# A change to a kernel

A Trainium2 kernel in raw Bass. Each change is traced through the code before it is run; then its result is given, and at the end why.

## The inputs

From the reference program:

~~~python
D_MODEL = 1024
BATCH = 1
SEQ = 256
DEPTH = 1
DEC_BATCH = 8
DEC_SEQ = 8
PAST_LEN = 2048
PAGE_SIZE = 128
D_CONF = D_MODEL
CONF_KERNEL = 31
D_SSM = D_MODEL
SSM_HEAD_DIM = 64
SSM_HEADS = D_SSM // SSM_HEAD_DIM
SSM_GROUPS = 2
SSM_HPG = SSM_HEADS // SSM_GROUPS
SSM_STATE = 128
SSM_CONV = 4
SSD_CHUNK = 128
XBC_DIM = D_SSM + 2 * SSM_GROUPS * SSM_STATE
D_MIX = D_CONF + D_SSM
IN_COLS = 2 * D_CONF + D_SSM + XBC_DIM + SSM_HEADS
MOE_GROUPS = 4
EXPERTS_PER_GROUP = 8
N_EXPERTS = MOE_GROUPS * EXPERTS_PER_GROUP
TOP_K_INNER = 2
D_EXPERT = D_MODEL // 2
EPS = 1e-6
kernel_name = 'hymba_conformer_ssd_hmoe_step'
~~~

The reference program's inputs, by name, type and shape:

~~~text
x_prompt: float32 [1, 256, 1024]
x_sample: float32 [8, 8, 1024]
state_conf_conv: float32 [1, 8, 30, 1024]
state_ssm_conv: float32 [1, 8, 3, 1536]
state_ssm: float32 [1, 8, 16, 64, 128]
ln_mix: float32 [1, 1024]
w_in: float32 [1, 1024, 4624]
conf_dw_w: float32 [1, 31, 1024]
conf_dw_b: float32 [1, 1024]
conf_ln_g: float32 [1, 1024]
conf_ln_b: float32 [1, 1024]
ssm_conv_w: float32 [1, 4, 1536]
ssm_conv_b: float32 [1, 1536]
ssm_dt_bias: float32 [1, 16]
ssm_a_log: float32 [1, 16]
ssm_d: float32 [1, 16]
ssm_norm_g: float32 [1, 1024]
w_out: float32 [1, 2048, 1024]
ln_ffn: float32 [1, 1024]
router_group_w: float32 [1, 1024, 4]
router_group_b: float32 [1, 4]
router_expert_w: float32 [1, 4, 1024, 8]
router_expert_b: float32 [1, 4, 8]
expert_w_gate: float32 [1, 32, 1024, 512]
expert_w_up: float32 [1, 32, 1024, 512]
expert_w_down: float32 [1, 32, 512, 1024]
ln_final: float32 [1024]
~~~

## The kernel

This version passes the check below. Parts that the changes do not touch are left out, as marked.

~~~python
from contextlib import ExitStack
import concourse.bass as bass
from concourse import mybir
ALU = mybir.AluOpType
ACT = mybir.ActivationFunctionType
AX = mybir.AxisListType
F32 = mybir.dt.float32
I32 = mybir.dt.int32
P = 128
D = 1024
KD = D // P
TP = 256
NB, TB = 8, 8
TS = NB * TB
T = TP + TS
TILES = [(0, 128), (128, 128), (256, 64)]
NC = D // P
# ... lines 18 to 20 left out
SH = SW - 1
H, HD, NS, G = 16, 64, 128, 2
XBC = D + 2 * G * NS
XC_N = XBC // P
C_UA, C_UB, C_Z, C_X, C_DT = 0, D, 2 * D, 3 * D, 3 * D + XBC
SEQ_W = HIST + TB
U_W = HIST + TP + NB * SEQ_W
XSEQ_W = SH + TB
X_W = SH + TP + NB * XSEQ_W
EPS = 1e-6
NE, EG, NG = 32, 8, 4
FE = 512
CAP = 64
# ... lines 34 to 36 left out
R = 6
UNIT = 4096
UNITS = ["ub0", "ua0", "ub1", "ua1", "x0", "x1", "x2", "z0", "z1", "o0", "o1", "o2", "o3"]
N_MIX = len(UNITS)
LATE = NE - 8
# ... lines 42 to 46 left out
EXPERT = expert_units()
E_AT = {unit: j for j, unit in enumerate(EXPERT)}
# ... lines 49 to 54 left out
        for c0 in (4 * half, 4 * half + 2):
# ... lines 56 to 112 left out
    for n, (name, _) in enumerate(JOBS):
# ... lines 114 to 131 left out
def moe_jobs():
    tokens = lambda i: [("tokens", (i, h), "xgt", 2 * i + h + 1) for h in range(2)]
    down = lambda i: [("down", 2 * i + j, "yo", 2 * i + j + 1) for j in range(2)]
# ... lines 135 to 146 left out
def build(nc, A, O):
    hn_dram = nc.dram_tensor("hn_scratch", (T, D), F32).ap()
    with ExitStack() as ctx:
# ... lines 150 to 152 left out
        def S(name):
            if name not in sems:
                sems[name] = ctx.enter_context(nc.semaphore("s_" + name))
            return sems[name]
        bank = [ctx.enter_context(nc.psum_tensor(f"bank{i}", [P, 512], F32)) for i in range(8)]
        ring = sb("ring", [P, R, UNIT])
        xv = sb("x_v_y", [P, 3 * D + 2 * NC * T])
        xtf, vy = xv[:, 0:3 * D], xv[:, 3 * D:]
        xt = xtf.rearrange("p (r d) -> p r d", r=3)
        ra = sb("region_a", [P, NC * U_W + KD * T])
        rb = sb("region_b", [P, XC_N * X_W])
        zz = sb("zz", [P, NC, T])
        xcx = sb("xcx", [P, XC_N * (T + SH + TS)])
# ... lines 166 to 170 left out
        zf, vf, xcf, yf = flat(zz), vy[:, 0:NC * T], xcx[:, 0:XC_N * T], vy[:, NC * T:]
        ident = sb("ident", [P, P])
        masks = sb("masks", [P, 5 * P])
        tri, later, before, ones = (masks[:, P * i:P * i + P] for i in range(4))
# ... lines 175 to 185 left out
        ssq = sb("ssq", [P, 8])
        rst = sb("rst", [P, 8])
# ... lines 188 to 192 left out
        u = ra[:, 0:NC * U_W].rearrange("p (c t) -> p c t", c=NC)
        u_seq = u[:, :, HIST + TP:].rearrange("p c (b w) -> p c b w", b=NB)
        ht = ra[:, NC * U_W:].rearrange("p (k t) -> p k t", k=KD)
        xb = rb[:, :].rearrange("p (c t) -> p c t", c=XC_N)
# ... lines 197 to 204 left out
        wdt = xtf[:, 2304:2304 + KD * H].rearrange("p (k h) -> p k h", k=KD)
        us_rows = xcf[0:HIST + TS, 0:D]
        dtr = yf[:, 0:T]
        xdt = [ring[:, 0, 2 * D:3 * D], rb[:, D:2 * D]]
        xdt2 = rb[:, 2 * D:2 * D + 512]
        bm = rb[:, 2560:3072].rearrange("p (b n) -> p b n", b=NB // 2)
        bt = [xtf[:, 2816:3072], rb[:, 3072:3328]]
        bt2 = rb[:, 3584:3712]
        cbm2 = rb[:, 3712:3776]
        cbm = [xsf[:, G * P * r:G * P * r + G * P].rearrange("p (g i) -> p g i", g=G) for r in range(2)]
        seg = [ra[:, H * P * r:H * P * r + H * P].rearrange("p (h i) -> p h i", h=H) for r in range(2)]
        seg2 = ra[:, 4096:4608].rearrange("p (h i) -> p h i", h=H // G)
        yob = ra[:, 4096:4608]
        h0t = [ra[:, D * i:D * i + D] for i in range(4)]
        smask = [ring[:, 5, H * P * r:H * P * r + H * P].rearrange("p (h i) -> p h i", h=H) for r in range(2)]
        smask2 = xtf[:, 2304:2816].rearrange("p (h i) -> p h i", h=H // G)
        xw = [ring[:, 4, D * r:D * r + D] for r in range(2)]
        xw2 = xtf[:, 2304:2816]
        cm = ring[:, 4, 2 * D:2 * D + G * 576].rearrange("p (g x) -> p g x", g=G)
        eb = ring[:, 0, 0:D].rearrange("p (c i) -> p c i", c=NC)
        hp = ring[:, 0, D:2 * D].rearrange("p (c n) -> p c n", c=NC)
        hpt = ring[:, 0, 2 * D:3 * D].rearrange("p (c n) -> p c n", c=NC)
        xcs = ring[:, 0, 3 * D + T:3 * D + T + 5 * P]
        lnr = ring[:, 0, 3 * D:3 * D + T]
        dtk2, dta2, eat, dte2 = (dt2[:, i, :] for i in range(4))
        ebd = sp[:, 0:2, :].rearrange("p a b -> p (a b)")[:, 0:TS].rearrange("p (c b) -> p c b", c=NC)
        h0 = [ring[:, (N_MIX + c // 4) % R, D * (c % 4):D * (c % 4) + D].rearrange("p (b n) -> p b n", b=NB)
              for c in range(NC)]
        vsq = yt
# ... lines 234 to 240 stand in the diff
        hidt_more = xcx[:, 4096:4352].rearrange("p (k s) -> p k s", k=4)
        own_half = [slice(CAP * b, CAP * b + CAP) for b in range(2)]
        sil = [ra[own_half[b], UNIT:UNIT + 512] for b in range(2)]
        hid = [ra[own_half[b], UNIT + 512:UNIT + 1024] for b in range(2)]
        yo = zf[:, D:2 * D]
        yo_more = [zf[0:CAP, 512:1024], zf[0:CAP, 2048:2560]]
        wr = zf[:, 2048:2048 + KD * 36].rearrange("p (k n) -> p k n", k=KD)
        rbias = zf[:, 2336:2372]
        gfin, gfin_few = ra[:, 0:D], ra[:, D:D + 512]
        y_rows, y_few, junk = (vy[:, D:3 * D].rearrange("p (r d) -> p r d", r=2), vy[:, 3 * D:3 * D + 512],
                               vy[:, 3 * D + 512:4 * D])
        at = [UNIT]
        def moe(n):
            at[0] += n
            assert at[0] <= NC * U_W + KD * T
            return ra[:, at[0] - n:at[0]]
# ... lines 257 to 261 left out
        og, sg4, t4 = (r3(moe(3 * NG)) for _ in range(3))
        le, o1, o2, s8, t8 = (r3(moe(3 * EG)) for _ in range(5))
        t32 = r3(moe(3 * NE))
        at[0] = UNIT + 1024
        cols = moe(3 * 16).rearrange("p (n r) -> p n r", r=3)
        val = moe(2 * 3 * 2 * NE).rearrange("p (o u c e) -> p o u c e", o=2, u=3, c=2)
        osel = zf[:, 0:2 * 3 * CAP].rearrange("p (o u s) -> p o u s", o=2, u=3)
        first = zf[:, 2048:2048 + 3 * P].rearrange("p (u s) -> p u s", u=3)
        first_off, first_at = (zf[:, 2048 + 3 * P + 6 * b:2048 + 3 * P + 6 * b + 6].rearrange("p (u j) -> p u j", u=3)
                               for b in range(2))
        slotno = moe(CAP)
# ... lines 273 to 278 left out
        gcur = [moe(1).bitcast(I32) for _ in range(2)]
        mcount = moe(1).bitcast(I32)
        wait_word = moe(6)
# ... lines 282 to 287 stand in the diff
            return bank[M[kind, at] % 3]
        def job_free(pe, kind, at):
            n = M[kind, at]
# ... lines 291 to 295 left out
        def toks(r):
            return slice(TILES[r][0], TILES[r][0] + TILES[r][1])
        def bc(ap, shape):
            return ap.to_broadcast(shape)
        def wait(eng, sem, value):
            if isinstance(value, int) and value <= 0:
                return
            eng.wait_ge(sem, value)
        def wait_apart(eng, sem, value):
            eng.wait_ge(S("ident"), 1)
            eng.wait_ge(sem, value)
# ... lines 307 to 313 left out
        def got(eng, *name):
            eng.wait_ge(filled, J[name] + 1)
# ... lines 316 to 319 left out
        def after_read(eng, *name):
            eng.wait_ge(*read_of(name))
        ring_in = [S(f"ring_in{s}") for s in range(R)]
        def landed(eng, unit):
            n = UNITS.index(unit)
# ... lines 325 to 341 stand in the diff
        w_in = A["w_in"][0].rearrange("(p k) c -> p k c", k=KD)
        w_out = A["w_out"][0].rearrange("(c p) n -> p c n", p=P)
        def expert_src(m, e):
            w = [A["expert_w_gate"], A["expert_w_up"], A["expert_w_down"]][m % 3]
            v = w[0, e] if isinstance(e, int) else w[0, bass.ds(e, 1)].rearrange("e a b -> (e a) b")
            return v.rearrange("(p k) f -> p (k f)", p=P)
        @block.sync
        def _(sp_):
            def load_x(r, sem):
                t0, n = TILES[r]
                src = A["x_prompt"][0, t0:t0 + n, :] if r < 2 else A["x_sample"].rearrange("b t d -> (b t) d")
                sp_.dma_start(xt[0:n, r, :], src).then_inc(sem, 16)
# ... lines 354 to 359 left out
            def slot_free(n):
                if n >= R:
                    old = UNITS[n - R]
                    if old == "o3":
                        sp_.wait_ge(filled, J[("outs",)] + 1)
                    elif old[0] == "o":
                        sp_.wait_ge(S("wo_used"), int(old[1]) + 1)
                    else:
                        sp_.wait_ge(filled, J[last[old]] + 1)
            def load_unit(n):
                kind, i = UNITS[n][:-1], int(UNITS[n][-1])
                if kind == "o":
                    dst, src = ring[:, n % R, :].rearrange("p (c n) -> p c n", c=4), w_out[:, 4 * i:4 * i + 4, :]
                else:
                    c0 = col[kind] + 512 * i
                    dst, src = ring[:, n % R, :].rearrange("p (k c) -> p k c", k=KD), w_in[:, :, c0:c0 + 512]
                if n == 0:
                    sp_.dma_start(dst[:, 0:KD // 2, :], src[:, 0:KD // 2, :]).then_inc(S("first_unit"), 16)
                    dst, src = dst[:, KD // 2:, :], src[:, KD // 2:, :]
                sp_.dma_start(dst, src).then_inc(ring_in[n % R], 16)
            n_o0 = UNITS.index("o0")
            for n in range(n_o0 + 1):
                slot_free(n)
                load_unit(n)
                if n == 1:
                    def ld(dst, src):
                        r0, n_rows = 0, dst.shape[0]
                        while r0 < n_rows:
                            n_ = next(m for m in (112, 16, 8, 4, 2, 1) if m <= n_rows - r0)
                            sp_.dma_start(dst[r0:r0 + n_, :], src[r0:r0 + n_, :]).then_inc(S("par_in"), 16)
# ... lines 390 to 393 left out
                        ld(pst[row:row + 1, :], A[name])
                    ld(sst[0:SW, :], A["ssm_conv_w"][0])
                    ld(sst[SW:SW + 1, :], A["ssm_conv_b"])
# ... lines 397 to 404 stand in the diff
                for c in range(4 * half, 4 * half + 4):
                    sp_.dma_start(h0[c], pair(A["state_ssm"], c)).then_inc(S(f"h0_in{half}"), 16)
            load_states(0)
# ... lines 408 to 422 left out
            load_expert(0)
            for c in range(NC):
                sp_.wait_ge(S("h0_new"), c + 1)
                sp_.dma_start(pair(O["new_ssm_sample"], c), h0[c]).then_inc(S(f"h0_out{c // 4}"), 16)
                if c == 1:
                    slot_free(N_MIX + 2)
                    load_expert(1)
                if c == 3:
                    sp_.wait_ge(S("h0_out0"), 64)
                    load_expert(2)
                if c == 4:
                    slot_free(N_MIX + 3)
                    load_expert(3)
            sp_.wait_ge(filled, J[("sts", NC - 1, 1)] + 1)
            load_x(2, S("x_again"))
# ... lines 438 to 457 stand in the diff
            sp_.wait_ge(S("gu_done"), 1)
            for j in (n_slot, n_slot + 1):
                load_half(j, 1, expert_in[j % n_slot])
            def place_free(j):
                m, e = EXPERT[j - n_slot]
                sp_.wait_ge(S("gu_done") if m < 2 else S("dn_done"), e + 1)
            for j in range(n_slot + 2, len(EXPERT)):
                m, e = EXPERT[j]
                if m == 2 or e < LATE:
                    place_free(j)
                    load_expert(j)
                elif m == 0:
                    for h in range(2):
                        for j_ in (j, j + 1):
                            if h == 0:
                                place_free(j_)
                            load_half(j_, h, S(f"late_half{e}") if h == 0 else expert_in[j_ % n_slot])
# ... lines 475 to 483 left out
            with sp_.If(over > CAP):
                sp_.wait_ge(S("dn_done"), NE)
                with sp_.Fori(0, MAXPASS - 1) as q:
                    with sp_.Fori(0, NE) as e:
                        sp_.wait_ge(S("sl_next"), q * NE + e + 1)
                        for m in range(3):
                            sp_.dma_start(ring[:, m, :], expert_src(m, e)).then_inc(S("sl_w"), 16)
# ... lines 491 to 501 left out
        def _(pool):
# ... lines 503 to 509 left out
            pool.memset(ssq[:, 7:8], EPS).then_inc(S("eps"), 1)
# ... lines 511 to 606 left out
            pool.dma_start(wr[:, :, 0:NG], A["router_group_w"][0].rearrange("(p k) n -> p k n", k=KD))\
                .then_inc(S("wr_in"), 16)
            for g in range(NG):
                pool.dma_start(wr[:, :, NG + EG * g:NG + EG * g + EG],
                               A["router_expert_w"][0, g].rearrange("(p k) n -> p k n", k=KD))\
# ... lines 612 to 616 left out
            pool.iota(slotno.rearrange("p (h j i) -> p h j i", h=2, i=2),
                      [[CAP // 2, 2], [1, CAP // 4], [CAP // 4, 2]], base=0,
                      channel_multiplier=0, allow_small_or_imprecise_dtypes=True)
            pool.iota(desc4, [[-1, NG]], base=NG, channel_multiplier=0, allow_small_or_imprecise_dtypes=True)
            pool.iota(desc8, [[-1, EG]], base=EG, channel_multiplier=0, allow_small_or_imprecise_dtypes=True)
            pool.iota(tokid, [[P, 3]], base=-int(BIG), channel_multiplier=1, allow_small_or_imprecise_dtypes=True)
            pool.iota(tokno, [[1, T]], base=0, channel_multiplier=0, allow_small_or_imprecise_dtypes=True)
# ... lines 624 to 631 stand in the diff
            for i in range(NE // 2):
                wait(pool, S("xg_T"), 2 * i)
                pool.indirect_dma_start(gat, None, hn_dram[:, :],
                                        bass.IndirectOffsetOnAxis(ap=gpair[:, i:i + 1], axis=0),
                                        bounds_check=T - 1, oob_is_err=False).then_inc(S("gath"), 16)
                if i == 0:
                    pool.memset(wait_word[:, 0:1], 0.0).then_inc(S("gath_begun"), 1)
# ... lines 639 to 641 left out
            with pool.If(over > CAP):
                pool.wait_ge(S("xg_T"), NE)
                pool.memset(gat[0:CAP, :], 0.0).then_inc(S("sl_next"), 1)
                with pool.Fori(0, MAXPASS - 1) as q:
                    pool.wait_ge(S("sl_idx"), q + 1)
                    carry_wait(2)
                    with pool.Fori(0, NE) as e:
# ... lines 649 to 652 left out
                        pool.indirect_dma_start(gat[0:CAP, :], None, hn_dram[:, :],
                                                bass.IndirectOffsetOnAxis(ap=gcur[0][0:CAP, 0:1], axis=0),
# ... lines 655 to 659 left out
        def _(pe):
            pe.wait_ge(S("ident"), 1)
            for r, (t0, n) in enumerate(TILES):
                pe.wait_ge(S("xn"), r + 1)
                for q in range(2):
                    pt = take(pe, "xt", r, q)
                    for k in range(4):
                        ins = pe.transpose(pt[:, P * k:P * k + n], xt[0:n, r, 4 * q + k:D:KD], ident[0:n, 0:n])
                    ins.then_inc(filled, 1)
            pe.wait_ge(*read_of(("xt", 2, 1)))
            def project(name, unit, c):
                pt = take(pe, *name)
                first = name == ("in", "b", 0)
                if first:
                    pe.wait_ge(S("first_unit"), 16)
                    w, m = ring[:, 0, :].rearrange("p (k c) -> p k c", k=KD)[:, :, 0:P], P
                else:
                    w, m = landed(pe, unit).rearrange("p (k c) -> p k c", k=KD)[:, :, P * c:P * c + P], P
                for k in range(KD):
                    if first and k == KD // 2:
# ... lines 680 to 899 left out
            for i in range(NB // 2):
                for b in STATE_ORDER[2 * i + 2:2 * i + 4]:
                    states_T(b)
                for g in range(G):
                    for j in range(2):
                        b = STATE_ORDER[2 * i + j]
                        after_read(pe, "h0T", b, g)
                        rows, c0 = TS * g + 32 * j, TS * b + 32 * j
# ... lines 908 to 927 left out
            def out_rows(c, r, q):
                w = landed(pe, f"o{c // 4}").rearrange("p (c n) -> p c n", c=4)[:, c % 4, 512 * q:512 * q + 512]
                mix = vv[:, c, toks(r)] if c < NC else yt[:, c - NC, toks(r)]
                dst = ob[2 * r + q][:, :] if r < 2 else ob[4][64 * q:64 * q + 64, :]
                return pe.matmul(dst, mix, w, start=c == 0, stop=c == 2 * NC - 1)
            for c in range(2 * NC - 4):
# ... lines 934 to 940 left out
                if c % 4 == 3:
                    ins.then_inc(S("wo_used"), 1)
# ... lines 943 to 960 left out
            def h2_T(r):
                n = TILES[r][1]
                pe.wait_ge(S("x2"), r + 1)
                for q in range(2):
                    pt = take(pe, "h2", r, q)
                    for k in range(4):
                        ins = pe.transpose(pt[:, P * k:P * k + n], xt[0:n, r, 4 * q + k:D:KD], ident[0:n, 0:n])
                    ins.then_inc(filled, 1)
            def logits(pt, r):
                t0, n = TILES[r]
                for k in range(KD):
                    if k % 4 == 0:
                        after_read(pe, "h2", r, k // 4)
                    ins = pe.matmul(pt[0:n, 36 * r:36 * r + 36], h2t[:, k, t0:t0 + n], wr[:, k, :],
                                    start=k == 0, stop=k == KD - 1)
# ... lines 976 to 989 left out
            def residual(r, halves=range(2)):
                n = TILES[r][1]
                pe.wait_ge(S("x2"), r + 1)
                for q in halves:
# ... lines 994 to 1001 stand in the diff
                k = TILES[r][1]
                return pe.matmul(pt[:, NE * to:NE * (to + n)].rearrange("p (a e) -> p a e", e=NE), m[0:k, :],
                                 bc(aa[0:k, r:r + 1, :], [k, n, NE]), **st)
# ... lines 1005 to 1010 left out
            residual(2)
            pe.wait_ge(S("first"), 1)
            pt = take(pe, "first")
            for r in range(3):
# ... lines 1015 to 1021 stand in the diff
                    for h in range(2):
                        ins = pe.matmul(pt[CAP * h:CAP * h + CAP, 0:2 * NE], osel[0:n, w, r, :],
# ... lines 1024 to 1029 left out
            pe.wait_ge(free["act"], len([1 for _, who in JOBS if who == "act"]))
            def tokens_T(i, h):
                to = job_free(pe, "tokens", (i, h))
                for k in range(4):
                    ins = pe.transpose(to[:, P * k:P * k + P], gat[:, 4 * h + k:D:KD], ident[:, :])
                ins.then_inc(S("xg_T"), 1)
            def tokens_T_more():
                for k in range(KD):
                    ins = pe.transpose(b_t[:, CAP * k:CAP * k + CAP], gat[0:CAP, k:D:KD], ident[0:CAP, 0:CAP])
# ... lines 1039 to 1041 left out
            def gate_up(to, x, wg, wu, first=False, late=None):
                for k in range(KD):
                    st = dict(start=k == 0, stop=k == KD - 1)
                    if first and k == 4:
                        pe.wait_ge(S("xgt"), 2)
# ... lines 1047 to 1054 stand in the diff
            def hidden_T(i):
                to = job_free(pe, "hidden", i)
                pe.wait_ge(S("hid"), 2 * i + 2)
                for k in range(4):
                    ins = pe.transpose(to[:, P * k:P * k + P], hid_pair[:, k:FE:4], ident[:, :])
                ins.then_inc(S("hid_T"), 1)
            def hidden_T_more():
                for k in range(4):
                    ins = pe.transpose(b_t[:, CAP * k:CAP * k + CAP], hid[0][:, k:FE:4], ident[0:CAP, 0:CAP])
                return ins
            def down(to, x, wd):
# ... lines 1066 to 1078 stand in the diff
                w_down = expert_landed(pe, 2, e)
                pe.wait_ge(S("hidt"), e // 2 + 1)
                down(job_free(pe, "down", e), hidt[:, :, own_half[e % 2]], w_down).then_inc(S("dn_done"), 1)
            def to_tile(rows, of, r, q, end=False):
                t0, n = TILES[r]
                dst = acc[2 * r + q][:, :] if r < 2 else acc[4][TS * q:TS * q + TS, :]
                return pe.matmul(dst, rows[:, t0:t0 + n], of[q][0:rows.shape[0], :], start=False, stop=end)
# ... lines 1086 to 1091 left out
            def combine(i, part):
                if part == 0:
                    pe.wait_ge(S("places"), i + 1)
                    pe.wait_ge(S("yo"), 2 * i + 2)
                ins = to_tokens(back[i % 2], yo_of, (PARTS[:3], PARTS[3:5], PARTS[5:])[part])
                if part == 2:
# ... lines 1098 to 1102 left out
            for i in range(NE // 2):
                for e in (2 * i, 2 * i + 1):
                    if i and e % 2:
                        combine(i - 1, 0)
# ... lines 1107 to 1113 stand in the diff
                    gate_up(to, xgt[:, :, own_half[e % 2]], gate, up, first=e == 0,
                            late=e if e >= LATE else None).then_inc(S("gu_done"), 1)
                more = i + 1 < NE // 2
# ... lines 1117 to 1132 left out
            down_half(job_free(pe, "down", NE - 1), hidt[:, :, own_half[1]], w_down, 0).then_inc(S("dn_half"), 1)
            pe.wait_ge(S("hidt"), NE // 2)
            down_half(job_bank("hidden", NE // 2 - 1), hidt[:, :, own_half[1]], w_down, 1).then_inc(S("dn_done"), 1)
            with pe.If(over > CAP):
                pe.wait_ge(S("yo"), NE)
                with pe.Fori(0, MAXPASS - 1) as q:
                    pe.wait_ge(S("sl_osel"), q + 1)
                    slot_values(b_gu).then_inc(S("sl_slots"), 1)
                    wait_apart(pe, S("sl_idx"), q + 1)
                    with pe.Fori(0, NE) as e:
                        n = q * NE + e
                        pe.wait_ge(S("sl_g"), 16 * (n + 1))
                        carry_wait()
# ... lines 1146 to 1156 stand in the diff
            pe.wait_ge(S("yo"), NE - 1)
            pe.wait_ge(S("yo_half"), 1)
            for r in range(2):
# ... lines 1160 to 1166 left out
        def _(act):
            act.dma_start(lnmix[:, :], A["ln_mix"].rearrange("a (p k) -> (a p) k", k=KD)).then_inc(S("mix_in"), 16)
            act.wait_ge(S("eps"), 1)
            act.activation(rst[:, 7:8], ssq[:, 7:8], ACT.Sqrt)
            for r, (t0, n) in enumerate(TILES):
                act.wait_ge(S(f"x_in{r}"), 16)
                act.activation(yf[0:n, D:2 * D], xt[0:n, r, :], ACT.Square, accum_out=ssq[0:n, r:r + 1])\
                    .then_inc(S("sq"), 1)
                act.wait_ge(S("sq"), r + 1)
                act.activation(rst[:, r:r + 1], ssq[:, r:r + 1], ACT.Sqrt, scale=1.0 / D, bias=ssq[:, 7:8])\
                    .then_inc(S("rt"), 1)
            act.wait_ge(S("rinv_in"), 1)
            act.activation(xt[0:TS, 2, :], xt[0:TS, 2, :], ACT.Copy, scale=rst[0:TS, 5:6]).then_inc(S("xn"), 1)
            act.wait_ge(ring_in[0], 16)
            ld = lambda dst, src: act.dma_start(dst, src).then_inc(S("ssm_in"), 16)
# ... lines 1182 to 1186 left out
            ld(lnffn[:, :], A["ln_ffn"].rearrange("a (p k) -> (a p) k", k=KD))
            def glu_parts(c0):
                for c in (c0, c0 + 1):
# ... lines 1190 to 1192 left out
                for c in (c0, c0 + 1):
                    pt = got(act, "in", "a", c)
                    wait(act, S("glu"), c - 1)
                    act.activation(uac[c % 2], pt[:, 0:T], ACT.Copy).then_inc(free["act"], 1)
            act.wait_ge(filled, J[("xt", 2, 1)] + 1)
# ... lines 1198 to 1201 left out
            act.activation(par[:, :, :], v[:, :, N_SPAR:], ACT.Copy).then_inc(S("par"), 1)
            act.wait_ge(S("consts"), 1)
            def state_cols(v, c0, n):
# ... lines 1205 to 1237 left out
            for c in range(XC_N):
                pt = got(act, "in", "x", c)
                act.activation(xb[:, c, SH:SH + TP], pt[:, 0:TP], ACT.Copy)
                act.activation(xs[:, c, :], pt[:, TP - SH:T], ACT.Copy).then_inc(free["act"], 1)
                if c == 3:
# ... lines 1243 to 1245 left out
                    act.activation(sp[:, 1, :], sp[:, 0, :], ACT.Exp, scale=-1.0).then_inc(S("dt_exp"), 1)
# ... lines 1247 to 1264 left out
            def quarters(name, dst):
                act.activation(dst, got(act, name)[:, 0:T], ACT.Copy, scale=1.0 / 32).then_inc(free["act"], 1)
# ... lines 1267 to 1298 left out
            act.activation(vsq, vv[:, :, :], ACT.Square).then_inc(S("vsq"), 1)
            z_tile(6, ACT.Copy)
# ... lines 1301 to 1304 left out
            act.activation(lnr, got(act, "var")[:, 0:T], ACT.Sqrt, scale=1.0 / D, bias=ssq[:, 7:8])\
                .then_inc(free["act"], 1)
            z_tile(7, ACT.Copy)
            for q in range(2):
                act.activation(yt[:, 4 * q:4 * q + 4, toks(0)], c4(got(act, "yd", 0, q)), ACT.Copy)\
                    .then_inc(free["act"], 1)
            for q in range(2):
                act.activation(hp[:, 4 * q:4 * q + 4, :], c4(got(act, "st", 0, q)), ACT.Copy).then_inc(free["act"], 1)
# ... lines 1313 to 1321 left out
            for q in range(2):
                act.activation(hpt[:, 4 * q:4 * q + 4, :], c4(got(act, "hpT", q)), ACT.Copy).then_inc(free["act"], 1)
# ... lines 1324 to 1326 left out
            def v_silu(c):
                act.activation(vv[:, c, :], vv[:, c, :], ACT.Silu, scale=par[:, c, R_LNG:R_LNG + 1],
# ... lines 1329 to 1331 left out
            for c, b in enumerate(STATE_ORDER):
# ... lines 1333 to 1335 left out
                act.activation(h0t[c % 4][:, 0:512], pt[:, :], ACT.Copy).then_inc(free["act"], 1)
# ... lines 1337 to 1339 left out
            act.activation(sq, yt[:, :, :], ACT.Square).then_inc(S("ysq"), 1)
            quarters("rms4", rs[:, 0, :])
            quarters("rms14", rs[:, 1, :])
            for g, name in enumerate(("rms", "rms1")):
                pt = got(act, name)
                act.activation(rs[:, g, :], pt[:, 0:T], ACT.Sqrt, scale=1.0 / (D // G), bias=ssq[:, 7:8])\
                    .then_inc(free["act"], 1)
            def square2(r):
                n = TILES[r][1]
                act.wait_ge(S("x2"), r + 1)
                act.activation(zf[0:n, 0:D], xt[0:n, r, :], ACT.Square, accum_out=ssq[0:n, r:r + 1])\
                    .then_inc(S("sq2"), 1)
                act.wait_ge(S("sq2"), r + 1)
                act.activation(rst[:, r:r + 1], ssq[:, r:r + 1], ACT.Sqrt, scale=1.0 / D, bias=ssq[:, 7:8])\
                    .then_inc(S("rt2"), 1)
# ... lines 1355 to 1367 stand in the diff
            act.activation(cols[:, M_E, :], cols[:, M_D, :], ACT.Exp).then_inc(S("e_exp"), 1)
            def silu(e):
                b = e % 2
                act.wait_ge(S("gu_done"), e + 1)
                wait(act, S("hid"), e - 1)
                act.activation(sil[b], job_bank("gate", e)[0:CAP, :], ACT.Silu).then_inc(S("sil"), 1)
            def rows_back(e):
                act.wait_ge(S("dn_done"), e + 1)
                pt = job_bank("down", e)
                for q in range(2):
                    ins = act.activation(yo[own_half[e % 2], 512 * q:512 * q + 512],
                                         pt[CAP * q:CAP * q + CAP, :], ACT.Copy)
                ins.then_inc(S("yo"), 1)
            for i in range(NE // 2):
# ... lines 1382 to 1385 left out
                act.activation(hidt, job_bank("hidden", i)[:, :].rearrange("p (k s) -> p k s", k=4), ACT.Copy)\
# ... lines 1387 to 1391 left out
            with act.If(over > CAP):
                with act.Fori(0, MAXPASS - 1) as q:
                    with act.Fori(0, NE) as e:
                        n = q * NE + e
                        act.wait_ge(S("sl_gu"), n + 1)
                        act.activation(sil[0], b_gu[0:CAP, :], ACT.Silu).then_inc(S("sl_sil"), 1)
                        act.wait_ge(S("sl_hT"), n + 1)
                        act.activation(hidt_more, b_t[:, 0:4 * CAP].rearrange("p (k s) -> p k s", k=4), ACT.Copy)\
                            .then_inc(S("sl_hidt"), 1)
            act.activation(ssq[:, 6:7], ssq[:, 7:8], ACT.Sqrt)
            def square3(m, i, to):
                act.wait_ge(S("summed"), i + 1)
                act.activation(junk, acc[m][:, :], ACT.Square, accum_out=to).then_inc(S("sq3"), 1)
                act.wait_ge(S("sq3"), i + 1)
            def part(to, of, rows):
                act.activation(to, of, ACT.Identity, scale=1.0 / D, bias=ssq[rows, 7:8]).then_inc(S("part3"), 1)
            def root(to, of, rest, n):
                act.wait_ge(S("part3"), n)
                act.activation(to, of, ACT.Sqrt, scale=1.0 / D, bias=rest).then_inc(S("rt3"), 1)
            square3(0, 0, ssq[:, 0:1])
            part(rst[:, 7:8], ssq[:, 0:1], slice(0, P))
            square3(2, 1, ssq[:, 1:2])
            part(ssq[:, 5:6], ssq[:, 1:2], slice(0, P))
            square3(1, 2, ssq[:, 3:4])
# ... lines 1416 to 1428 left out
        def _(dve):
# ... lines 1430 to 1455 left out
            dve.reciprocal(rst[:, 5:6], rst[:, 2:3]).then_inc(S("rinv_in"), 1)
# ... lines 1457 to 1459 left out
            def conv(src, dst, w, bias_row, taps, chunks, ready, sem, step, between=None):
                n = 0
                for c0 in range(0, chunks, 2):
# ... lines 1463 to 1465 left out
                    for k in range(taps):
                        for c in (c0, c0 + 1):
                            v, acc = src[:, c, k:k + TP], bank[6 + c % 2][:, 0:TP]
                            o = acc if k < taps - 1 else dst[:, c, 0:TP]
                            if k == 0:
                                wait(dve, sem, c - 1)
                                ins = dve.tensor_scalar(o, v, w[:, c, 0:1], w[:, c, bias_row:bias_row + 1],
                                                        ALU.mult, ALU.add)
                            else:
                                dve.wait_ge(step, n if k == taps - 1 and c > c0 else n - 1)
# ... lines 1476 to 1479 left out
                            else:
                                ins.then_inc(sem, 1)
# ... lines 1482 to 1643 left out
            def inverse(r):
                dve.wait_ge(S("rt2"), r + 1)
                dve.reciprocal(rst[:, 3 + r:4 + r], rst[:, r:r + 1]).then_inc(S("rinv"), 1)
# ... lines 1647 to 1702 left out
            tt_(first.rearrange("p u (j s) -> p u j s", j=2), bc(slotno.unsqueeze(1).unsqueeze(1), [P, 3, 2, CAP]),
                bc(first_at.unsqueeze(3), [P, 3, 2, CAP]), ALU.is_equal).then_inc(S("first"), 1)
# ... lines 1705 to 1717 left out
            tt_(val[:, :, :, 1, :], ee, bc(cols[:, M_W1:M_W2 + 1, :].unsqueeze(3), [P, 2, 3, NE]), ALU.mult)
            after_read(dve, "rank")
            link(dve.tensor_reduce(places_of, tee, AX.X, ALU.add))
# ... lines 1721 to 1726 stand in the diff
            after_read(dve, "first")
            link(dve.tensor_reduce(cols[:, M_T, 0:1], cnt, AX.X, ALU.max))
            dve.tensor_copy(mcount, cols[:, M_T, 0:1]).then_inc(S("count_ready"), 1)
# ... lines 1730 to 1733 left out
            def pair_values(pt):
                for j in range(2):
                    rows = slice(CAP * j, CAP * j + CAP)
# ... lines 1737 to 1739 left out
            def pair_indices(pt):
                for j in range(2):
                    rows = slice(CAP * j, CAP * j + CAP)
# ... lines 1743 to 1752 left out
            def tokens_more():
                return tt_(xgt_more, b_t[:, :].rearrange("p (k s) -> p k s", k=KD),
                           bc(lnffn[:, :].unsqueeze(2), [P, KD, CAP]), ALU.mult)
# ... lines 1756 to 1759 left out
            for i in range(NE // 2):
                wait(dve, S("hid_T"), i)
                for e in (2 * i, 2 * i + 1):
                    dve.wait_ge(S("sil"), e + 1)
                    tt_(hid[e % 2], sil[e % 2], job_bank("gate", e)[CAP:P, :], ALU.mult).then_inc(S("hid"), 1)
# ... lines 1765 to 1770 left out
            def half_back(pt, q):
                for h in range(2):
                    ins = dve.tensor_copy(yo[own_half[1], 512 * q + 256 * h:512 * q + 256 * h + 256],
                                          pt[CAP * h:CAP * h + CAP, 0:256])
# ... lines 1775 to 1782 left out
            half_back(job_bank("down", NE - 1), 0).then_inc(S("yo_half"), 1)
# ... lines 1784 to 1786 left out
            with dve.If(over > CAP):
                dve.wait_ge(S("added"), NE // 2 - 1)
                with dve.Fori(0, MAXPASS - 1) as q:
                    dve.wait_ge(S("sl_next"), q * NE + 1)
                    dve.tensor_scalar(places_of, places_of, -float(CAP), None, ALU.add).then_inc(S("sl_own"), 1)
# ... lines 1792 to 1794 left out
                    slot_indices(b_gu).then_inc(S("sl_idx"), 1)
                    wait_apart(dve, S("sl_idx"), q + 1)
                    with dve.Fori(0, NE) as e:
# ... lines 1798 to 1801 left out
                        tt_(hid[0], sil[0], b_gu[CAP:P, :], ALU.mult).then_inc(S("sl_hid"), 1)
                        places(0, gtok[:, bass.ds(e, 1)], wsl[:, bass.ds(e, 1)]).then_inc(S("sl_places"), 1)
                        dve.wait_ge(S("sl_places"), n + 1)
                        dve.wait_ge(S("sl_dn"), n + 1)
# ... lines 1806 to 1811 left out
            def scaled(dst, m, r, gain):
                stt(dst, acc[m][:, :], rst[:, 3 + r:4 + r], gain, ALU.mult, ALU.mult).then_inc(S("y_final"), 1)
# ... lines 1814 to 1833 left out
    arrays, ins, outs = {}, {}, {}
# ... lines 1835 to 1837 left out
        ins[name] = nc.dram_tensor(f"in_{name}", a.shape, mybir.dt.from_np(a.dtype), kind="ExternalInput").ap()
# ... lines 1839 to 1843 left out
~~~

## The check

Each version is built for the chip and then run in the instruction-level simulator with its race detector on. The run must end, and the outputs must be finite and agree with the reference within bounds. A version can fail by a data race, a semaphore race, a deadlock, NaN or inf, wrong values, a read of memory that it has not written, or a refusal by the build. The simulator fills memory that was never written with NaN and refuses most reads of bytes that still belong to an earlier tile. The race detector takes semaphore waits and drains, with what follows from them, as order. Queue order serves between TensorE's matmuls and transposes, except in the row-tile case below; on another engine it does not order a compute instruction's write after an earlier compute instruction's read, whatever the distance. It also counts as data races, when nothing orders them, two engines on one PSUM bank and 32-partition quadrant, reads included; two matmuls from different row tiles of one tiling mode into one bank and quadrant; and two Pool instructions in which different Q7 cores both read or both write the same 16 partitions, the cores being counted from each operand's start partition. A wait on an engine's compute instruction covers its earlier compute instructions. Most reads of SBUF or PSUM bytes last written under another tensor's name are refused, padding included.

## Change 1, to the kernel above

~~~diff
--- before.py
+++ after.py
@@ -234,7 +234,6 @@
         rs = ra[:, 0:2 * T].rearrange("p (g t) -> p g t", g=G)
         sq = rb[:, 0:NC * T].rearrange("p (c t) -> p c t", c=NC)
         h2t = ra[:, 0:KD * T].rearrange("p (k t) -> p k t", k=KD)
-        hn = vy[:, 0:3 * D].rearrange("p (r d) -> p r d", r=3)
         xgt = zf[:, 0:D].rearrange("p (k s) -> p k s", k=KD)
         xgt_more = zf[:, 0:512].rearrange("p (k s) -> p k s", k=KD)
         hidt = xcx[:, 4096:4608].rearrange("p (k s) -> p k s", k=4)
@@ -282,6 +281,7 @@
         tokno = moe(T)
         back = [masks[:, T * b:T * b + T] for b in range(2)]
         gat = moe(D)
+        hn = [zf[:, 0:D], zf[:, D:2 * D], gat]
         hid_pair = ra[:, UNIT + 512:UNIT + 1024]
         b_gu, b_t, b_dn = bank[0], bank[1], bank[2]
         def job_bank(kind, at):
@@ -325,17 +325,38 @@
             eng.wait_ge(ring_in[n % R], 16 * (n // R + 1))
             return ring[:, n % R, :]
         mix_slot = [ring[:, (N_MIX + m) % R, :] for m in range(R)]
-        e_slot = [xcx[:, 0:UNIT], mix_slot[2], mix_slot[0], mix_slot[3], rb[:, 0:UNIT], mix_slot[1], mix_slot[4],
-                  mix_slot[5], ra[:, 0:UNIT], vy[:, D:D + UNIT], xv[:, 0:UNIT]]
+        x_at, v_at, y_at = (lambda c0, n, o=o: xv[:, o + FE * c0:o + FE * (c0 + n)] for o in (0, 3 * D, 3 * D + NC * T))
+        ra_at = lambda c0, n: ra[:, FE * c0:FE * (c0 + n)]
+        whole = lambda t: [(t, 0, KD)]
+        e_slot = [whole(t) for t in (xcx[:, 0:UNIT], mix_slot[2], mix_slot[0], mix_slot[3], rb[:, 0:UNIT], mix_slot[1],
+                                     mix_slot[4])]
+        e_slot += [[(v_at(0, 5), 0, 5), (ra_at(5, 3), 5, 8)], whole(mix_slot[5]),
+                   [(y_at(0, 5), 0, 5), (ra_at(0, 3), 5, 8)], [(ra_at(3, 2), 0, 2), (x_at(0, 6), 2, 8)]]
         n_slot = len(e_slot)
         expert_in = [S(f"expert_in{s}") for s in range(n_slot)]
+        def pieces(j, a=0, b=KD):
+            return [(t[:, FE * (max(a, c0) - c0):FE * (min(b, c1) - c0)], max(a, c0), min(b, c1))
+                    for t, c0, c1 in e_slot[j % n_slot] if max(a, c0) < min(b, c1)]
+        def chunk_of(slot, c, c0=0, n=FE):
+            t, first_c, _ = next(part for part in slot if part[1] <= c < part[2])
+            return t[:, FE * (c - first_c) + c0:FE * (c - first_c) + c0 + n]
+        def own_parts(j):
+            m, e = EXPERT[j]
+            if j == n_slot - 1:
+                return [(0, 2), (2, 4), (4, KD)]
+            if j in (n_slot, n_slot + 1) or (m < 2 and e >= LATE):
+                return [(KD // 2, KD)]
+            return [(0, KD)]
+        landed_at = {}
+        for j in range(len(EXPERT)):
+            landed_at[j] = landed_at.get(j - n_slot, 0) + sum(len(pieces(j, a, b)) for a, b in own_parts(j))
+        def half_pieces(e):
+            return sum(len(pieces(E_AT[m, e], 0, KD // 2)) for m in range(2))
         def expert_landed(eng, m, e):
             j = E_AT[m, e]
-            if j == n_slot - 2:
-                eng.wait_ge(S("tenth_half"), 16)
             if j in (n_slot, n_slot + 1):
                 eng.wait_ge(S("first_halves"), 32)
-            eng.wait_ge(expert_in[j % n_slot], 16 * (j // n_slot + 1))
+            eng.wait_ge(expert_in[j % n_slot], 16 * landed_at[j])
             return e_slot[j % n_slot]
         ctx.enter_context(nc.allow_non_contiguous_dma(reason="small parameters and state rows"))
         block = ctx.enter_context(nc.Block())
@@ -397,8 +418,11 @@
                     ld(sstate, A["state_ssm_conv"][0].rearrange("b t c -> (b t) c"))
                     for h in range(2):
                         ld(cstate[h], A["state_conf_conv"][0, 4 * h:4 * h + 4].rearrange("b t c -> (b t) c"))
+            def load_part(j, a, b, sem):
+                for dst, c0, c1 in pieces(j, a, b):
+                    sp_.dma_start(dst, expert_src(*EXPERT[j])[:, FE * c0:FE * c1]).then_inc(sem, 16)
             def load_expert(j):
-                sp_.dma_start(e_slot[j % n_slot], expert_src(*EXPERT[j])).then_inc(expert_in[j % n_slot], 16)
+                load_part(j, 0, KD, expert_in[j % n_slot])
             pair = lambda t, c: t[0, :, 2 * c:2 * c + 2].rearrange("b h p n -> (h p) b n")
             def load_states(half):
                 slot_free(N_MIX + half)
@@ -438,20 +462,23 @@
             load_expert(4)
             sp_.wait_ge(S("h0_out1"), 64)
             load_expert(5)
-            for m in range(4, R):
-                slot_free(N_MIX + m)
-                load_expert(m + 2)
+            slot_free(N_MIX + 4)
+            load_expert(6)
+            sp_.wait_ge(S("wo_used"), 2)
+            load_expert(7)
+            slot_free(N_MIX + 5)
+            load_expert(8)
+            load_part(9, 0, 5, expert_in[9])
             sp_.wait_ge(filled, J[("lg2",)] + 1)
-            load_expert(n_slot - 3)
+            load_part(9, 5, KD, expert_in[9])
+            load_part(10, 0, 2, expert_in[10])
+            sp_.wait_ge(S("hn_out"), 48)
+            sp_.wait_ge(S("kept0"), 1)
+            load_part(10, 2, 4, expert_in[10])
+            sp_.wait_ge(S("kept"), 1)
+            load_part(10, 4, KD, expert_in[10])
             def load_half(j, h, sem):
-                part = slice(UNIT // 2 * h, UNIT // 2 * h + UNIT // 2)
-                sp_.dma_start(e_slot[j % n_slot][:, part], expert_src(*EXPERT[j])[:, part]).then_inc(sem, 16)
-            sp_.wait_ge(S("hn_out"), 48)
-            load_half(n_slot - 2, 0, S("tenth_half"))
-            sp_.wait_ge(S("gath_begun"), 1)
-            load_half(n_slot - 2, 1, expert_in[n_slot - 2])
-            sp_.wait_ge(S("kept"), 1)
-            load_expert(n_slot - 1)
+                load_part(j, KD // 2 * h, KD // 2 * h + KD // 2, sem)
             sp_.wait_ge(S("gu_half"), 1)
             for j in (n_slot, n_slot + 1):
                 load_half(j, 0, S("first_halves"))
@@ -624,8 +651,8 @@
             pool.memset(halfrow, 0.0)
             pool.memset(gidx, int(BIG)).then_inc(S("rconst"), 1)
             pool.wait_ge(filled, J[("outs",)] + 1)
+            pool.wait_ge(S("hn_out"), 48)
             link(pool.memset(gat, 0.0))
-            pool.wait_ge(S("hn_out"), 48)
             pool.wait_ge(S("idx"), 1)
             def carry_wait(w):
                 pool.tensor_tensor(wait_word[:, w:w + 1], halfrow, halfrow, ALU.add)
@@ -994,8 +1021,7 @@
                     dst = acc[2 * r + q][:, :] if r < 2 else acc[4][TS * q:TS * q + TS, :]
                     ins = pe.matmul(dst, ident[0:n, 0:n], xt[0:n, r, 512 * q:512 * q + 512], start=True, stop=False)
                 return ins
-            residual(0)
-            residual(1, [0])
+            residual(0).then_inc(S("kept0"), 1)
             pe.wait_ge(S("chosen"), 1)
             pt = take(pe, "rank")
             def counts(m, r, to, n=1, **st):
@@ -1015,7 +1041,7 @@
                 n = TILES[r][1]
                 ins = pe.matmul(pt[:, 0:1], first[0:n, r, :], tokid[0:n, r:r + 1], start=r == 0, stop=r == 2)
             ins.then_inc(filled, 1)
-            residual(1, [1]).then_inc(S("kept"), 1)
+            residual(1).then_inc(S("kept"), 1)
             def slot_values(pt):
                 for n_, (r, w) in enumerate([(r, w) for r in range(3) for w in range(2)]):
                     n = TILES[r][1]
@@ -1047,8 +1073,8 @@
                     if late is not None and k == 4:
                         expert_landed(pe, 0, late)
                         expert_landed(pe, 1, late)
-                    pe.matmul(to[0:CAP, :], x[:, k, :], wg[:, FE * k:FE * k + FE], **st)
-                    ins = pe.matmul(to[CAP:P, :], x[:, k, :], wu[:, FE * k:FE * k + FE], **st)
+                    pe.matmul(to[0:CAP, :], x[:, k, :], chunk_of(wg, k), **st)
+                    ins = pe.matmul(to[CAP:P, :], x[:, k, :], chunk_of(wu, k), **st)
                     if first and k == 3:
                         ins.then_inc(S("gu_half"), 1)
                 return ins
@@ -1066,13 +1092,12 @@
                 for k in range(4):
                     for q in range(2):
                         ins = pe.matmul(to[CAP * q:CAP * q + CAP, :], x[:, k, :],
-                                        wd[:, D * k + 512 * q:D * k + 512 * q + 512], start=k == 0, stop=k == 3)
+                                        chunk_of(wd, 2 * k + q), start=k == 0, stop=k == 3)
                 return ins
             def down_half(to, x, wd, q):
                 for k in range(4):
                     for h in range(2):
-                        c0 = D * k + 512 * q + 256 * h
-                        ins = pe.matmul(to[CAP * h:CAP * h + CAP, 0:256], x[:, k, :], wd[:, c0:c0 + 256],
+                        ins = pe.matmul(to[CAP * h:CAP * h + CAP, 0:256], x[:, k, :], chunk_of(wd, 2 * k + q, 256 * h, 256),
                                         start=k == 0, stop=k == 3)
                 return ins
             def expert_down(e):
@@ -1107,7 +1132,7 @@
                     if e < LATE:
                         gate, up = expert_landed(pe, 0, e), expert_landed(pe, 1, e)
                     else:
-                        pe.wait_ge(S(f"late_half{e}"), 32)
+                        pe.wait_ge(S(f"late_half{e}"), 16 * half_pieces(e))
                         gate, up = (e_slot[E_AT[m, e] % n_slot] for m in range(2))
                     to = job_free(pe, "gate", e)
                     pe.wait_ge(S("xgt"), 2 * i + 2 if e else 1)
@@ -1146,11 +1171,11 @@
                         tokens_T_more().then_inc(S("sl_xT"), 1)
                         pe.wait_ge(S("sl_x"), n + 1)
                         pe.wait_ge(S("sl_w"), 48 * (n + 1))
-                        gate_up(b_gu, xgt_more, ring[:, 0, :], ring[:, 1, :]).then_inc(S("sl_gu"), 1)
+                        gate_up(b_gu, xgt_more, whole(ring[:, 0, :]), whole(ring[:, 1, :])).then_inc(S("sl_gu"), 1)
                         wait_apart(pe, S("sl_hid"), n + 1)
                         hidden_T_more().then_inc(S("sl_hT"), 1)
                         pe.wait_ge(S("sl_hidt"), n + 1)
-                        down(b_dn, hidt_more, ring[:, 2, :]).then_inc(S("sl_dn"), 1)
+                        down(b_dn, hidt_more, whole(ring[:, 2, :])).then_inc(S("sl_dn"), 1)
                         wait_apart(pe, S("sl_y"), n + 1)
                         to_tokens(back[0][0:CAP, :], yo_more).then_inc(S("sl_back"), 1)
             pe.wait_ge(S("places"), NE // 2)
@@ -1355,13 +1380,13 @@
             def normed(r):
                 n = TILES[r][1]
                 act.wait_ge(S("rinv"), r + 1)
-                act.activation(hn[0:n, r, :], xt[0:n, r, :], ACT.Copy, scale=rst[0:n, 3 + r:4 + r])\
+                act.activation(hn[r][0:n, :], xt[0:n, r, :], ACT.Copy, scale=rst[0:n, 3 + r:4 + r])\
                     .then_inc(S("hn"), 1)
             for r, (t0, n) in enumerate(TILES):
                 square2(r)
                 normed(r)
                 act.wait_ge(S("hn"), r + 1)
-                act.dma_start(hn_dram[t0:t0 + n, :], hn[0:n, r, :]).then_inc(S("hn_out"), 16)
+                act.dma_start(hn_dram[t0:t0 + n, :], hn[r][0:n, :]).then_inc(S("hn_out"), 16)
             act.wait_ge(S("g_in"), 1)
             act.activation(sg4[:, :, :], sg4[:, :, :], ACT.Exp).then_inc(S("g_exp"), 1)
             act.wait_ge(S("e_in"), 1)
@@ -1721,6 +1746,7 @@
             def slot_select():
                 return tt_(osel.rearrange("p o u s -> p (o u) s"), bc(slotno.unsqueeze(1), [P, 6, CAP]),
                            bc(places_of.rearrange("p n r -> p (n r)").unsqueeze(2), [P, 6, CAP]), ALU.is_equal)
+            dve.wait_ge(S("hn_out"), 48)
             slot_select().then_inc(S("osel"), 1)
             dve.wait_ge(S("idx"), 1)
             dve.sem_inc(free["dve"], 1)
~~~

### Trace

1. The hunks in order.
 - `hn` in `vy[:, 0:3 * D]` is removed.
 - New `hn = [zf[:, 0:D], zf[:, D:2 * D], gat]`.
 - `e_slot` becomes lists of pieces over `ra`, `xv`, `ring`, `rb` and `xcx`. `pieces`, `chunk_of`, `own_parts`, `landed_at` and `half_pieces` are new, and semaphore `tenth_half` goes.
 - `load_part` is new and `load_expert` uses it.
 - The sync queue loads slots 6 to 10 with waits on `wo_used`, `lg2`, `hn_out`, `kept0` and `kept`.
 - Pool waits on `hn_out` before the memset of `gat`.
 - `residual(0)` increments `kept0`. `residual(1)` runs whole after "first".
 - `gate_up`, `down` and `down_half` index through `chunk_of`. The `late_half` wait is 16 × pieces, and the overflow pass uses `whole`.
 - ACT's `normed` and its DMA use `hn[r]`.
 - DVE waits for `hn_out` 48 before `slot_select`.

2. Piece sizes. FE = 512 and KD = 8, so a full unit is 4096 columns. Slot 7 is `v_at(0, 5)` = xv 3072 to 5632 plus `ra_at(5, 3)` = ra 2560 to 4096. Slot 9 is `y_at(0, 5)` = xv 5632 to 8192 plus ra 0 to 1536. Slot 10 is ra 1536 to 2560 plus xv 0 to 3072. With NC*T = 2560, xv has 3072 + 5120 = 8192 columns, so slot 9 ends exactly at its end. No pair of slots overlaps, and every address is in bounds.

3. Does `chunk_of` select the same data? For `down`, the old start was D*k + 512*q = 512*(2k + q), which is chunk 2k + q. For `down_half`, c0 = 256*h inside that chunk. For k = 3, q = 1 this is chunk 7, the last one, and `gate_up` with k = 7 is chunk 7 too. No operand straddles a piece. This closes.

4. Counts. Slot 10's first load makes parts (0,2), (2,4) and (4,8). The first lies in ra, the other two in xv, so there are three DMAs and `landed_at[10]` = 3, which is a wait for 48. Slot 9 gets (0,5) and (5,8), two DMAs, against `own_parts(9)` = (0,8) with 2 pieces, a wait for 32. Slot 7 gets 2. For j = 11 and 12 the slots 0 and 1 are whole, so each half is one DMA: `first_halves` reaches 32, and the own part adds one. For a late unit in slot 7 or 9, half (0,4) is one piece and (4,8) is two. In slot 10, (0,4) is two and (4,8) is one. `half_pieces` and `landed_at` use the same `pieces` as `load_part`, so the waits ask for what is posted. Each is a wait for the full sum posted so far, and the next trip on a slot starts only after `place_free`. No semaphore fault here.

5. Is slot 7 free at `wo_used` 2? `out_rows` reads `vv[:, c, ...]` for c < NC, and the increment at c = 7 is the second. A wait on it covers every earlier PE read of `vv`. The first 512 columns of each `h0t` block in ra 0 to 4096 are written by ACT for the state transposes; the printed PE sample loop stands before `out_rows`. The lines between are left out, so the exact last PE read of `h0t` is not visible, but PE order puts the printed ones before `wo_used`. `h2t` ends at 8*320 = 2560, where the ra piece starts. No fault is shown.

6. Slot 9, part (0,5), overwrites `yt`. `slot_free(18)` looks up UNITS[12] = "o3" and waits `filled` for ("outs",), which follows the last output matmuls. Slot 9's (5,8) and slot 10's (0,2) overwrite `h2t` columns 0 to 2560 after ("lg2",), behind the logits that read it. Both close, as `filled` is incremented by the PE instruction itself.

7. Slot 10's (2,4) is xv 0 to 1024, which is `xt` row 0. Its readers are `normed(0)` and the ACT square, and PE's `h2_T` and `residual(0)`. `hn_out` at 48 follows all three `normed` runs through `act.wait_ge(S("hn"), r + 1)`, and `kept0` follows `residual(0)`. Part (4,8) is rows 1 and 2, after `kept`; `residual(2)` stands before `residual(1)` on PE. `residual` returns `ins`, so `.then_inc` is legal. These close.

8. Can the sync queue deadlock on `kept0`? `residual(0)` needs `x2` 1 and stands before the wait on `chosen`, and `hn_out` depends on ACT alone with `x2` and `rinv`. None of these printed waits needs slot 10. The DVE wait on `hn_out` before `slot_select` likewise depends on ACT work issued before ACT's `g_in` wait. `gath_begun` keeps its increment and loses its waiter, which is harmless.

9. `hn[2]` is `gat`. Pool's `memset(gat, 0.0)` now comes after `hn_out` 48, so the write follows both the ACT write and the DMA read. `hn_out` is waited on only at 48, the full sum of three DMAs. This closes.

10. `hn[0]` and `hn[1]` are in `zf`. Later writers: `osel` is zf 0 to 384, now behind the DVE wait on 48. `wr` starts at 2048, beyond `hn[1]`. What else writes zf 0 to 1024 while the DMA out of `hn[0]` is outstanding? The ACT helper `square2`, which this diff leaves alone, has `act.activation(zf[0:n, 0:D], xt[0:n, r, :], ACT.Square, accum_out=ssq[0:n, r:r + 1])`. That is exactly `hn[0]`.

11. The loop by hand. Trip r = 0: `square2(0)` writes zf[0:128, 0:1024], `sq2` is waited to 1, and `rt2` goes to 1. `normed(0)` waits `rinv` 1 and writes the normalised row block into the same bytes. ACT waits `hn` 1, then `act.dma_start(hn_dram[0:128, :], hn[0][0:128, :])` is issued with `hn_out` += 16. Trip r = 1: `square2(1)` waits `x2` 2 and writes squares into zf[0:128, 0:1024]. Trip r = 2 writes zf[0:64, 0:1024] again. Formerly zf 0 to D was only scratch for the squares, and `hn` lay in `vy`.

12. Does anything order the DMA's read before the write of trip 1? The waits between them are `x2` 2 and nothing else. ACT issued the DMA, but "DMA: Bandwidth & Descriptors" in the Trainium skill describes the transfer as running on the SDMA engines, with the full increment of its completion semaphore as the ordering available; issuing does not order it. The printed waits on `hn_out` are in sync, Pool and DVE, all at 48, a value that needs the DMAs of trips 1 and 2 themselves. ACT has none. The increments of `x2` are in left-out lines; a producer of the second residual tile that waits for `hn_out` 16 would close this, but no printed line shows one, and every printed wait on that semaphore is at 48. An `x2` 2 behind a wait for 48 would instead deadlock, since trip 1 needs `x2` 2 before its DMA.

13. Consequence: the read by the DMA of `hn[0]` and ACT's write of squares meet on 128 partitions × 4096 bytes. On some timings squares would also reach `hn_dram` rows 0 to 127, and the gather would fetch them. The race detector needs only the missing order.

14. `hn[1]` at zf 1024 to 2048 is not touched by `square2`, and its next printed writer is `yo`, far behind the gather. So the fault is confined to `hn[0]`.

15. Weighing. The piece bookkeeping, slot releases, the `gat` memset and the DVE wait all close. The fault of steps 10 to 12 likely follows, as no printed line orders the pair, and comes before expert work starts. Wrong values would be only a possible later effect. The forecast is a data race in `zf[:, 0:D]` between the output DMA of tile 0 and `square2(1)`.

Verdict before the run: it fails with a data race (chance of passing: 4 in 100).

### Result

The version failed with a data race.

~~~text
RaceCondition: Single-core race (core 0)
WRITE(zz) without proper synchronization with prior op READ(zz) that updates s_hn_out to 16, but this WRITE only waited on s_hn_out >= 0. The prior op is SDMA packets on HWDGE queue of Activation (qActDynamicHW) engines 0,1,2,3,4,5,6,7,8,9,10,11,12,13,14,15 (#21 on engine 0).
Prior Instruction I-3906 : ACT DMACopy wait:S[s_hn]>=1 out=[dt.float32@hn_scratch_set:[[1024, 128], [1, 1024]]] in=[dt.float32@zz_set:[[2560, 128], [1, 1024]]] queue=qActDynamicHW mode=Copy oob_is_err=True cce_op=AluOpType.bypass single_packet=False ant_dge_precooked=True  update:S[s_hn_out]+=16
Current Instruction I-3908 : ACT Activation wait:S[s_x2]>=2 out=[dt.float32@zz_set:[[2560, 128], [1, 1024]], dt.float32@ssq_set+1:[[8, 128], [1, 1]]] in=[dt.float32@x_v_y_set+1024:[[8192, 128], [1, 1024]], 0, 1, 0] func=ActivationFunctionType.Square  update:S[s_sq2]++1
~~~

## Trying a fix

Steps 10 to 12 found this: the message's prior read, `s_hn_out` to 16, is tile 0's DMA from `hn[0]`, and its write, waiting only for `s_x2` 2, is `square2(1)`. The squares must avoid sent rows; `hn[r]`, which `normed(r)` overwrites anyway, serves without an added wait.

~~~diff
--- before.py
+++ after.py
@@ -1373,5 +1373,5 @@
                 n = TILES[r][1]
                 act.wait_ge(S("x2"), r + 1)
-                act.activation(zf[0:n, 0:D], xt[0:n, r, :], ACT.Square, accum_out=ssq[0:n, r:r + 1])\
+                act.activation(hn[r][0:n, :], xt[0:n, r, :], ACT.Square, accum_out=ssq[0:n, r:r + 1])\
                     .then_inc(S("sq2"), 1)
                 act.wait_ge(S("sq2"), r + 1)
~~~

Each tile's squares now go where, of the three DMAs to `hn_dram`, only that tile's reads later, and the wait for `sq2` at r + 1 orders them before `normed(r)`. No count or space changes. The new risk is that `hn[1]` and `gat` are written before the wait for `rinv`, so their older readers must be covered by `x2`, which is likely. A second fault in the left-out final loads, whose regions now belong to other slots, could still show. Chance of passing: 77 in 100.

The patched version passed the check.

The pass confirms the try: the patch cures the fault, adds no wait, and keeps every line of the change. The forecast's doubt about older readers of `hn[1]` and `gat` rested on left-out lines; the check found no race there, nor in the final loads it feared. The patched version was not run on a chip.

## Why change 1 failed

The deciding rule comes from the Trainium skill's DMA page: an engine's later write is ordered after a DMA's read by a wait for the full completion increment, and issuing the DMA from the same engine does not order it. Before the change no such wait was needed here, because `hn` lay in `vy` and the squares went to `zf`. The chip has no such order either, so squares could reach `hn_dram` rows 0 to 127 and be gathered.

The trace in hindsight. The forecast of a data race was right, and steps 10 to 12 decided it. Step 4 has one false clause: units 11 and 12, the second trip on slots 0 and 1, load behind `gu_half` 1 and `gu_done` 1, not behind `place_free`; its count of the increments is not affected. Step 5 rested partly on left-out lines for the last read of `h0t`, and step 12 left open who increments `x2`. The first run settles the second doubt: nothing upstream of `x2` 2 carried a wait for `hn_out` 16.

To carry over. When a buffer that a DMA reads is moved onto other bytes, list every remaining writer of those bytes, discarded activation outputs included, and check that each later write is ordered after the DMA's read, for an engine's write for instance by a wait for the DMA's full completion increment, or uses other bytes.
